# A change to a kernel

A Trainium2 kernel in Tile. Each change is traced through the code before it is run; then its result is given, and at the end why.

## The inputs

From the reference program:

~~~python
D_MODEL = 2048
BATCH = 1
SEQ = 256
DEPTH = 2
N_MIXERS = 2
N_CONF = (DEPTH + 1) // 2
N_MAMBA = DEPTH // 2
CONF_KERNEL = 31
D_FF = 4 * D_MODEL
MB_EXPAND = 2
D_INNER = MB_EXPAND * D_MODEL
MB_HEADDIM = 64
MB_HEADS = D_INNER // MB_HEADDIM
MB_GROUPS = 8
MB_HPG = MB_HEADS // MB_GROUPS
MB_STATE = 128
MB_CONV = 4
MB_CHUNK = 128
MB_CONV_CH = D_INNER + 2 * MB_GROUPS * MB_STATE
MB_IN_COLS = 2 * D_INNER + 2 * MB_GROUPS * MB_STATE + MB_HEADS
EPS = 1e-6
kernel_name = "hybrid_conformer_conv_mamba2_ssd_adaln"
_drawn_inputs = setup_inputs
def setup_inputs(seed: int = 0) -> dict:
    key = jax.random.key(seed)
    ks = jax.random.split(key, 32)
    f32 = jnp.float32
    def nrm(k, shape, scale):
        return jax.random.normal(k, shape, f32) * scale
    dt0 = jnp.exp(jax.random.uniform(ks[20], (N_MAMBA, MB_HEADS), f32, np.log(1e-3), np.log(1e-1)))
    dt_bias = dt0 + jnp.log(-jnp.expm1(-dt0))
    a_log = jnp.log(jax.random.uniform(ks[21], (N_MAMBA, MB_HEADS), f32, 1.0, 16.0))
    return {
        "x": nrm(ks[0], (BATCH, SEQ, D_MODEL), 1.0),
        "c": nrm(ks[1], (BATCH, D_MODEL), 1.0),
        "w_mod": nrm(ks[2], (DEPTH, D_MODEL, 6 * D_MODEL), 0.5 * D_MODEL ** -0.5),
        "b_mod": nrm(ks[3], (DEPTH, 6 * D_MODEL), 0.02),
        "norm_mix_g": 1.0 + nrm(ks[4], (DEPTH, D_MODEL), 0.02),
        "norm_mlp_g": 1.0 + nrm(ks[5], (DEPTH, D_MODEL), 0.02),
        "final_norm_g": 1.0 + nrm(ks[6], (D_MODEL,), 0.02),
        "cf_w_pw1": nrm(ks[7], (N_CONF, D_MODEL, 2 * D_MODEL), D_MODEL ** -0.5),
        "cf_b_pw1": nrm(ks[8], (N_CONF, 2 * D_MODEL), 0.02),
        "cf_w_dw": nrm(ks[9], (N_CONF, CONF_KERNEL, D_MODEL), CONF_KERNEL ** -0.5),
        "cf_b_dw": nrm(ks[10], (N_CONF, D_MODEL), 0.02),
        "cf_ln_g": 1.0 + nrm(ks[11], (N_CONF, D_MODEL), 0.02),
        "cf_ln_b": nrm(ks[12], (N_CONF, D_MODEL), 0.02),
        "cf_w_pw2": nrm(ks[13], (N_CONF, D_MODEL, D_MODEL), D_MODEL ** -0.5),
        "cf_b_pw2": nrm(ks[14], (N_CONF, D_MODEL), 0.02),
        "mb_w_in": nrm(ks[15], (N_MAMBA, D_MODEL, MB_IN_COLS), D_MODEL ** -0.5),
        "mb_conv_w": nrm(ks[16], (N_MAMBA, MB_CONV, MB_CONV_CH), MB_CONV ** -0.5),
        "mb_conv_b": nrm(ks[17], (N_MAMBA, MB_CONV_CH), 0.02),
        "mb_dt_bias": dt_bias,
        "mb_a_log": a_log,
        "mb_d": 1.0 + nrm(ks[18], (N_MAMBA, MB_HEADS), 0.02),
        "mb_norm_g": 1.0 + nrm(ks[19], (N_MAMBA, D_INNER), 0.02),
        "mb_w_out": nrm(ks[22], (N_MAMBA, D_INNER, D_MODEL), D_INNER ** -0.5),
        "mlp_w1": nrm(ks[23], (DEPTH, D_MODEL, D_FF), D_MODEL ** -0.5),
        "mlp_w2": nrm(ks[24], (DEPTH, D_FF, D_MODEL), D_FF ** -0.5),
    }
def setup_inputs(seed=0):
    import zlib
    import numpy as np
    out = dict(_drawn_inputs(seed))
    spreads = {}
    factors = {'norm_mix_g': 6.126,
     'norm_mlp_g': 4.384,
     'final_norm_g': 7.93,
     'cf_b_pw1': 8.0,
     'cf_b_dw': 6.936,
     'cf_ln_g': 8.0,
     'cf_ln_b': 8.0,
     'cf_b_pw2': 8.0,
     'mb_conv_b': 54.687,
     'mb_d': 64.0,
     'mb_norm_g': 64.0}
    for name, (base, spread) in spreads.items():
        noise = np.random.default_rng([zlib.crc32(name.encode()), seed]).standard_normal(out[name].shape)
        drawn = base * np.exp(spread * noise) if base else spread * noise
        out[name] = __import__('jax').numpy.asarray(drawn.astype(out[name].dtype))
    for name, factor in factors.items():
        out[name] = (out[name] * factor).astype(out[name].dtype)
    return out
~~~

## The kernel

This version passes the check below. Parts that the changes do not touch are left out, as marked.

~~~python
import numpy as np
from contextlib import ExitStack, nullcontext
import concourse.bass as bass
import concourse.tile as tile
from concourse import mybir
from concourse.masks import make_identity
F32 = mybir.dt.float32
F32R = mybir.dt.float32r
AF = mybir.ActivationFunctionType
ALU = mybir.AluOpType
PSUM = bass.MemoryType.PSUM
DRAM = bass.MemoryType.DRAM
P = 128
T = 256
D = 2048
NT = D // P
FF = 8192
TAPS = 31
HEADS = 64
GROUPS = 8
Q = 128
EPS = 1e-6
NEG = -1.0e30
SH1, SC1, G1, SH2, SC2, G2 = range(6)
def spread(n, slots):
    return [(i + 1) * n // slots - i * n // slots for i in range(slots)]
AHEAD, AHEAD_IN, AHEAD_OUT = 150, 200, 300
# ... lines 28 to 47 stand in the diff
    ("b_pw1", 32), ("w_dw", 16 * TAPS), ("b_dw", 16), ("ln_g", 16), ("ln_b", 16), ("b_pw2", 16),
    ("conv_w", 48 * 4), ("conv_b", 48), ("d_skip", 32), ("norm_g", 32), ("dt_bias", 1), ("a_log", 1),
]
OFF = {}
_o = 0
for _n, _w in _FIELDS:
    OFF[_n] = _o
# ... lines 55 to 62 left out
def layout(inp):
# ... lines 64 to 86 left out
    wm = a["w_mod"].reshape(2, D, 6, NT, P)
# ... lines 88 to 91 left out
    diag = np.zeros((DIAG, P, PE_TAPS, P), f)
# ... lines 93 to 112 left out
def lag(n):
    for _ in range(n):
        yield
class Trunk:
# ... lines 117 to 120 left out
        self.big = pool("big", bufs=1)
        self.wp = pool("wp", bufs=1)
        self.tp = pool("tp", bufs=2)
        self.mm = pool("mm", bufs=6, space=PSUM)
        self.ms = pool("ms", bufs=2, space=PSUM)
        self.dr = pool("dr", bufs=1, space=DRAM)
        self.uid = 0
        self.jobs = []
        self.todo = []
        self.ahead = AHEAD
        self.ring, self.rings = 0, ("wm", "hid", "hid")
        self.mod = {}
        self.rows_left = []
# ... lines 134 to 136 left out
    def nm(self, s):
        self.uid += 1
        return f"{s}_{self.uid}"
    def t(self, tag, shape, dt=F32, bufs=None):
        kw = {} if bufs is None else {"bufs": bufs}
        return self.tp.tile(shape, dt, tag=tag, name=self.nm(tag), **kw)
    def b(self, tag, shape, dt=F32, bufs=4):
        return self.big.tile(shape, dt, tag=tag, name=self.nm(tag), bufs=bufs)
    def bank(self, pool, tag):
        return pool.tile([P, 512], F32, tag=tag, name=self.nm(tag))
    def col(self, field, i, n=1):
        o = OFF[field] + i
        return self.par[:, o:o + n]
    def const(self, name, shape):
        return self.one.tile(shape, F32, tag=name, name=name)
    def prologue(self):
# ... lines 153 to 155 left out
        scb = self.const("scb", [P, D])
        self.scb = scb
        self.ones = self.const("ones", [P, P])
# ... lines 159 to 164 left out
        for i in range(4):
            ps = self.bank(self.mm, "mm")
# ... lines 167 to 170 left out
        self.ident = self.const("ident", [P, P])
# ... lines 172 to 176 left out
        self.eps = self.const("eps", [P, 1])
# ... lines 178 to 182 left out
    def mod_tile(self, layer, seg, kg):
        key = (layer, seg, kg)
        if key not in self.mod:
            self.mod[key] = self.one.tile([P, 4], F32, tag=f"mod{layer}{seg}{kg}",
                                          name=f"mod{layer}{seg}{kg}")
        return self.mod[key]
    def gemv(self, layer, seg, ct, parts=((0, 4),)):
        nc = self.nc
        self.ring += 1
        tag = self.rings[self.ring % len(self.rings)]
        w = self.b(tag, [P, D], bufs=4 if tag == "hid" else 2)
        self.stream(w, self.a["wmT"][layer, seg, ct])
        g, i = divmod(ct, 4)
        m = self.mod_tile(layer, seg, g)
        if (layer, seg, g) in PE_GROUPS:
            if i == 0:
                self.row_sums = self.bank(*self.side)
            for t in range(4):
                kt = 4 * i + t
                self.pe = nc.tensor.matmul(
                    self.row_sums[32 * t:32 * t + 32, :], lhsT=self.scol[:, kt:kt + 1].broadcast_to([P, 32]),
# ... lines 204 to 215 stand in the diff
    def columns(self):
        nc = self.nc
        ps, row, m, layer, seg, g, _ = self.rows_left.pop(0)
        with self.tc.issue_after(self.pe):
            for j in range(4):
                nc.tensor.matmul(ps[:, j:j + 1], lhsT=row[:, j * P:(j + 1) * P], rhs=self.sel[:, :1],
                                 start=j == 0, stop=True, skip_group_check=True)
        nc.scalar.copy(out=m, in_=ps[:, :4])
        self.mod_done(layer, seg, g)
    def mod_done(self, layer, seg, kg, i0=0, i1=4):
# ... lines 226 to 237 stand in the diff
        for _ in range(n):
            if self.jobs:
                self.gemv(*self.jobs.pop(0))
        for v in self.rows_left:
            v[-1] += 1
        if self.rows_left and self.rows_left[0][-1] > WAIT:
            self.columns()
    def need(self, layer, *segs, kg=3):
        while any(j[0] == layer and j[1] in segs and j[2] < 4 * kg + 4 for j in self.jobs):
# ... lines 247 to 272 stand in the diff
        wh, wl = w
        if single:
            mm(bank, wh[:, k, cs], x[:, t, :T], start=start, stop=False)
            mm(bank, wh[:, k, cs], x[:, t, T:], start=False, stop=False)
            mm(bank, wl[:, k, cs], x[:, t, :T], start=False, stop=stop)
# ... lines 278 to 294 stand in the diff
                    for k in range(2):
                        t = 2 * i + k
                        self.products(banks[j], hl, rhs[g], k, t, cs, single, g == 0 and t == 0, g == 3 and t == 3)
                    if g == 3 and i == 1:
                        evac(j, [banks[j]] if single else [banks[j][:, T:], banks[j][:, :T]])
                    if j % 2:
                        self.step()
    def block_t(self, src, rhs, evac):
        banks = [self.bank(self.mm, "mm") for _ in range(2)]
        mm = self.nc.tensor.matmul
        for g in range(4):
            w = self.load_w(src[g])
            with self.tc.high_priority(self.ahead):
                parts = self.split_w(w)
            for i, (wh, wl) in enumerate(parts):
                last = g == 3 and i == 1
                order = [(q, k) for q in range(2) for k in range(2)] if last else [
                    (q, k) for k in range(2) for q in range(2)]
                for q, k in order:
# ... lines 314 to 316 left out
                    mm(banks[q], lhsT=hi, rhs=wh[:, k, :], start=g == 0 and t == 0, stop=False)
                    mm(banks[q], lhsT=hi, rhs=wl[:, k, :], start=False, stop=False)
                    mm(banks[q], lhsT=lo, rhs=wh[:, k, :], start=False, stop=g == 3 and t == 3)
                    if last and k:
                        evac(q, banks[q])
                self.step()
                self.step()
    def step(self):
        while self.todo:
            try:
# ... lines 327 to 342 stand in the diff
                        for k in range(2):
                            t = 2 * i + k
                            self.products(o, hl, x, k, t, slice(j * P, (j + 1) * P), True,
                                          g == 0 and t == 0 and j < 2, g == 3 and t == 3)
                        if g == 3 and i == 1 and j >= 2:
                            for q in (j - 2, j):
                                evac(b, q, [banks[b][j - 2][:, (q // 2) * T:(q // 2 + 1) * T]])
    def total(self, parts):
        if len(parts) == 1:
            return parts[0]
        s = self.t("lo", [P, T], bufs=2)
        self.nc.scalar.copy(out=s, in_=parts[0])
        self.nc.vector.tensor_add(s, parts[1], s)
        return s
    def split_x(self, dst, t, src, bias=None):
        nc = self.nc
        hi, lo = dst[:, t, :T], dst[:, t, T:]
        if bias is None:
            self.hi = nc.scalar.copy(out=hi, in_=src).ins
            ins = nc.vector.tensor_tensor(out=lo, in0=src, in1=hi.bitcast(F32), op=ALU.subtract)
        else:
            self.hi = nc.scalar.activation(out=hi, in_=src, func=AF.Identity, bias=bias).ins
            ins = nc.vector.scalar_tensor_tensor(out=lo, in0=src, scalar=bias, in1=hi.bitcast(F32),
                                                 op0=ALU.add, op1=ALU.subtract)
        return ins.ins
    def rstd_bcast(self, sums, n):
        nc = self.nc
        r = self.rstd_cols(sums, n)
        dg = self.t("diag", [P, 2, P], bufs=1)
        nc.vector.tensor_tensor(out=dg, in0=self.ident.rearrange("p (o k) -> p o k", o=1).broadcast_to([P, 2, P]),
                                in1=r.rearrange("p (q o) -> p q o", o=1).broadcast_to([P, 2, P]), op=ALU.mult)
        ps = self.bank(self.ms, "ms")[:, :T]
        nc.tensor.matmul(ps, lhsT=self.ones, rhs=dg.rearrange("p q k -> p (q k)"), start=True, stop=True)
        return ps
    def rstd_cols(self, sums, n):
        nc = self.nc
        ps = self.bank(self.ms, "ms")
# ... lines 380 to 387 left out
    def spread(self, r):
        nc = self.nc
        dg = self.t("diag", [P, 2, P], bufs=1)
        ps = self.bank(self.ms, "ms")
        for q in range(2):
            nc.vector.tensor_scalar_mul(out=dg[:, q, :], in0=self.ident, scalar1=r[:, q:q + 1])
            nc.tensor.matmul(ps[:, q * P:(q + 1) * P], lhsT=self.ones, rhs=dg[:, q, :], start=True, stop=True)
        return ps[:, :T]
    def square_sum(self, sums, src, fold=True):
# ... lines 397 to 400 left out
        sq = self.t("sq" if sums else "ssum", [P, T], bufs=4 if sums else 1)
        nc.scalar.activation(out=sq, in_=src, func=AF.Square)
        return sums + [sq]
    def modulate(self, r, layer, sc, sh, g):
        ug = self.b("u", [P, 4, 2 * T], F32R)
        for t in range(4):
            m = self.t("nrm", [P, T], bufs=2)
            self.nc.vector.scalar_tensor_tensor(
                out=m, in0=self.h[g][:, t, :], scalar=self.mod_tile(layer, sc, g)[:, t:t + 1],
                in1=r, op0=ALU.mult, op1=ALU.mult)
            self.split = self.split_x(ug, t, m, self.mod_tile(layer, sh, g)[:, t:t + 1])
        return ug
    def conformer(self):
        nc, a = self.nc, self.a
        ss = []
        for g in range(4):
            sq = self.b("acc", [P, 4, T], bufs=5)
            for t in range(4):
                nc.scalar.activation(out=sq[:, t, :], in_=self.h[g][:, t, :], func=AF.Square)
                ss.append(sq[:, t, :])
        ps = self.bank(self.ms, "ms")[:, :T]
        for i, v in enumerate(ss):
# ... lines 423 to 429 stand in the diff
        vpad = [v[:, 4 * T + i * W:4 * T + (i + 1) * W] for v in room for i in range(3)]
        for v in vpad:
            nc.gpsimd.memset(v[:, :TAPS - 1], 0.0)
        dd = [self.b("acc", [P, 4, T], bufs=5) for _ in range(4)]
        st = {"m0": None, "sq": [], "sums": None}
        def vectors(g, t0, t1):
            for t in range(t0, t1):
                m = self.t("nrm", [P, T], bufs=2)
                nc.vector.scalar_tensor_tensor(
                    out=m, in0=self.h[g][:, t, :], scalar=self.mod_tile(0, SC1, g)[:, t:t + 1],
                    in1=r, op0=ALU.mult, op1=ALU.mult)
                nc.scalar.activation(out=u[g][:, t, :], in_=m, func=AF.Identity,
                                     bias=self.mod_tile(0, SH1, g)[:, t:t + 1])
        def glu(ct, bank):
            with self.tc.high_priority(AHEAD_GLU):
                sg = self.t("a", [P, T], bufs=3)
                st["gate"] = nc.scalar.activation(out=sg, in_=bank[:, T:], func=AF.Sigmoid,
                                                  bias=self.col("b_pw1", NT + ct)).ins
                nc.vector.scalar_tensor_tensor(out=vpad[ct % 12][:, TAPS - 1:], in0=bank[:, :T],
                                               scalar=self.col("b_pw1", ct), in1=sg, op0=ALU.add, op1=ALU.mult)
        def conv(ct):
            vp = vpad[ct % 12]
            few = ct >= NT - DIAG
# ... lines 453 to 461 stand in the diff
                i = ct - (NT - DIAG)
                part = (self.bank(self.mm, "mm") if i else self.bank(self.ms, "ms"))[:, :T]
                with self.tc.issue_after(self.pe):
                    for k in range(PE_TAPS):
                        nc.tensor.matmul(part, lhsT=diag[i][:, k, :], rhs=vp[:, k:k + T], start=k == 0,
                                         stop=k == PE_TAPS - 1)
            wide = products(four("wh"), k0)
            for k in range(k0 + 4, k1, 4):
                nc.vector.tensor_add(wide, wide, products(four("wl"), k))
            for k in range(k1, TAPS):
                o = wide[:, k % 4, :]
                nc.vector.scalar_tensor_tensor(out=o, in0=vp[:, k:k + T], scalar=self.col("w_dw", ct * TAPS + k),
                                               in1=o, op0=ALU.mult, op1=ALU.add)
            if few:
                nc.vector.tensor_add(wide[:, 0, :], part, wide[:, 0, :])
            nc.vector.tensor_add(wide[:, :2, :], wide[:, :2, :], wide[:, 2:, :])
            y = wide[:, 0, :]
            nc.vector.tensor_add(y, y, wide[:, 1, :])
            return y
        def close(ct, y):
            d = dd[ct // 4][:, ct % 4, :]
            if ct == 0:
                ps = self.bank(self.ms, "ms")
                with self.tc.issue_after(self.pe):
# ... lines 486 to 495 stand in the diff
                st["sums"] = self.bank(self.ms, "ms")
            with self.tc.issue_after(self.pe):
                for e in range(2):
                    for j in range(4):
                        nc.tensor.matmul(st["sums"][32 * j:32 * j + 32, e * T:(e + 1) * T], lhsT=self.ones[:, :32],
                                         rhs=st["sq"][4 * g + j][e], start=g == 0 and e == 0, stop=g == 2,
                                         skip_group_check=True)
        def native(blocks, done, pump=None, hook=None):
            banks = [[self.bank(self.mm, "mm") for _ in range(2)] for _ in blocks]
            ws = [None] * len(blocks)
            def load(i, g):
                ws[i] = self.load_w(a["pw1"][blocks[i], g])
            def products(i, g, t0, t1):
                b, w = blocks[i], ws[i]
                order = [(j, t) for t in range(t0, t1) for j in range(4)] if g == 0 else [
                    (j, t) for j in (0, 2, 1, 3) for t in range(t0, t1)]
                for j, t in order:
                    o = banks[i][j % 2][:, (j // 2) * T:(j // 2 + 1) * T]
                    self.pe = nc.tensor.matmul(o, lhsT=w[:, t, j * P:(j + 1) * P], rhs=u[g][:, t, :],
                                               start=g == 0 and t == 0 and j < 2, stop=g == 3 and t == 3,
                                               skip_group_check=True).ins
                    if g == 3 and t == 3 and j >= 2:
                        done(2 * b + j - 2, banks[i][j - 2])
            if len(blocks) == 1:
                for g in range(4):
                    if hook and g == 2:
                        hook()
                    load(0, g)
                    self.pump(pump(g))
                    products(0, g, 0, 4)
# ... lines 526 to 555 stand in the diff
        pump = lambda g: next(rate)
        y = conv(0)
        native([FIRST], glu, pump=pump, hook=lambda: close(0, y))
        ct = 1
        for b in range(FIRST + 1, 8):
            for _ in range(3):
                close(ct, conv(ct))
                ct += 1
            if b >= 6:
                moments(b - 6)
            if b == 7:
                self.rings = ("wm", "hid")
                diag = []
                for i in range(DIAG):
                    diag.append(self.b("hid", [P, PE_TAPS, P]))
                    self.stream(diag[i], a["diag"][i])
            native([b], glu, pump=pump)
        with self.tc.issue_after(st["gate"]):
            nc.scalar.activation(out=self.t("rcol", [P, 2])[:, :1], in_=self.eps, func=AF.Sqrt)
        moments(2)
        while ct < NT:
            close(ct, conv(ct))
            ct += 1
# ... lines 579 to 590 stand in the diff
                    self.pe = nc.tensor.matmul(ps[:, e * T:(e + 1) * T], lhsT=self.ones, rhs=st["sq"][i][e], start=False,
                                               stop=i == NT - 1, skip_group_check=True).ins
            mean, var, msq = (self.t("a", [P, T], bufs=3) for _ in range(3))
            nc.vector.tensor_scalar_mul(out=mean, in0=ps[:, :T], scalar1=1.0 / D)
            nc.scalar.activation(out=msq, in_=ps[:, :T], func=AF.Square, scale=1.0 / D)
# ... lines 596 to 648 stand in the diff
        h = lambda j: self.h[b][:, j, :]
        if "acc" in st:
            for j in range(4):
                nc.vector.scalar_tensor_tensor(out=h(j), in0=st["acc"][b][:, j, :], scalar=g(j), in1=h(j),
                                               op0=ALU.mult, op1=ALU.add)
        def evac(j, parts):
            with self.tc.high_priority(AHEAD_CHAIN if b == 3 else 0):
                for v in parts:
                    nc.vector.scalar_tensor_tensor(out=h(j), in0=v, scalar=g(j), in1=h(j), op0=ALU.mult, op1=ALU.add)
                st["ss"] = self.square_sum(st["ss"], h(j), fold=b < 3 or j < 2)
            if after:
                after(4 * b + j, h(j))
        return evac
    def into_acc(self, st, b, first):
        nc = self.nc
        def evac(j, parts):
# ... lines 665 to 673 left out
    def mlp(self, layer, ss, pump=None, after=None, first=None):
        nc, a = self.nc, self.a
        with self.tc.high_priority(AHEAD_CHAIN):
            r = self.rstd_bcast(ss, D)
        u = []
        st = {"acc": [None] * 4, "ss": []}
        gate = lambda b: self.mod_tile(layer, G2, b)
        self.sq_row = self.t("mom", [P, 2, 4], bufs=1)
        def make(g):
            self.need(layer, SC2, SH2, kg=g)
            with self.tc.high_priority(0 if g else AHEAD_CHAIN):
                u.append(self.modulate(r, layer, SC2, SH2, g))
            return u[g]
        for c in range(4):
            hid = [None] * 4
            def act(b, j, parts):
                if hid[b] is None:
                    self.rings = ("wm",)
                    hid[b] = self.b("hid", [P, 4, 2 * T], F32R)
                s = self.total(parts)
                q = self.t("a", [P, T], bufs=3)
                if len(parts) == 1:
                    nc.scalar.activation(out=q, in_=s, func=AF.Relu)
                    s = q
                    nc.vector.tensor_mul(q, q, q)
                else:
                    nc.vector.scalar_tensor_tensor(out=q, in0=s, scalar=0.0, in1=s, op0=ALU.max, op1=ALU.mult)
                self.split_x(hid[b], j, q)
            if c == 0:
                self.outer([a["w1"][layer, b] for b in range(OPEN)], make, act, first or (lambda g: 0))
                if layer == 1:
                    self.todo.append(self.to_rows())
            for b in range(0 if c else OPEN, 4):
                self.block(a["w1"][layer, 4 * c + b], u, lambda j, parts, b=b: act(b, j, parts), pump=pump)
            if layer == 1:
                for b in range(4):
                    self.block_t(a["w2"][layer, c, b], hid, self.into_rows(b, c == 3))
                continue
            for b in range(4):
                if c == 3:
                    self.need(layer, G2)
                ev = self.into_h(st, b, gate, after) if c == 3 else self.into_acc(st, b, c == 0)
                self.block(a["w2"][layer, c, b], hid, ev, pump=pump, single=c == 3 and b == 3)
        return st["ss"]
    def to_rows(self):
        nc = self.nc
        self.need(1, G2)
        self.ht = [self.b("wm", [P, D], bufs=2) for _ in range(2)]
        for b in range(4):
            for q in range(2):
                ps = self.bank(self.ms, "ms")
                for j in range(4):
                    nc.tensor.transpose(ps[:, j * P:(j + 1) * P], self.h[b][:, j, q * Q:(q + 1) * Q], self.ident)
                nc.scalar.copy(out=self.ht[q][:, b * 512:(b + 1) * 512], in_=ps)
                yield from lag(2)
        self.gate_row, self.fg_row = [], []
        for i in range(2):
            v = self.b("h", [P, 2, 512])
# ... lines 732 to 742 stand in the diff
            v = self.b("h", [P, 2, 512])
            src = self.a["fg"][:, i * 1024:(i + 1) * 1024]
            nc.scalar.dma_start(out=v.rearrange("p k n -> p (k n)"), in_=src.broadcast_to([P, 1024]))
            self.fg_row += [v[:, 0, :], v[:, 1, :]]
    def into_rows(self, b, last):
        nc = self.nc
        def evac(q, bank):
            h = self.ht[q][:, b * 512:(b + 1) * 512]
            v = self.t("t2", [P, 512], bufs=3)
            nc.vector.tensor_mul(v, bank, self.gate_row[b])
            if not last:
                nc.gpsimd.tensor_tensor(out=h, in0=h, in1=v, op=ALU.add)
                return
            nc.vector.tensor_add(h, h, v)
            nc.scalar.activation(out=v, in_=h, func=AF.Square, accum_out=self.sq_row[:, q, b:b + 1])
            nc.vector.tensor_mul(h, h, self.fg_row[b])
        return evac
    def mamba(self, ss):
# ... lines 761 to 776 left out
        def item(i, parts):
# ... lines 778 to 784 left out
            if k < 6:
                vp = self.xpad[self.nxp % 5]
# ... lines 787 to 802 left out
        def causal(cur, g, k, vp):
# ... lines 804 to 806 left out
            nc.scalar.activation(out=y, in_=vp[:, :T], func=AF.Identity, scale=self.col("conv_w", ch * 4),
                                 bias=self.col("conv_b", ch))
            for q in range(1, 4):
                ins = nc.vector.scalar_tensor_tensor(out=y, in0=vp[:, q:q + T], scalar=self.col("conv_w", ch * 4 + q),
# ... lines 811 to 817 left out
        self.ahead = AHEAD_IN
# ... lines 819 to 822 left out
        self.ahead = AHEAD_OUT
        st = {"acc": [None] * 4, "ss": []}
        gate = lambda b: self.mod_tile(1, G1, b)
        rate = iter(RATE_OUT)
        pump = lambda g: next(rate)
# ... lines 828 to 835 left out
        self.ahead = AHEAD
        return st["ss"]
    def time_steps(self, u):
# ... lines 839 to 843 left out
        for i in range(2):
            s8 = slice(8 * i, 8 * i + 8)
            wh = self.wp.tile([P, 8, P], F32R, tag="wh", name=self.nm("wh"), bufs=3)
            wl = self.wp.tile([P, 8, P], F32R, tag="wl", name=self.nm("wl"), bufs=3)
# ... lines 848 to 857 left out
        slots = iter(range(8))
# ... lines 859 to 899 left out
        ps = self.bank(self.ms, "ms")
        for i, src in enumerate((dt[:, :Q], dt[:, Q:], wend, ac[:, :Q], ac[:, Q:])):
# ... lines 902 to 907 left out
    def scores(self, g, c):
# ... lines 909 to 923 left out
        for q, m in enumerate(c["sco"]):
            src = self.ac_d[h0:h0 + 8, q * Q:(q + 1) * Q]
            nc.gpsimd.dma_start(out=m, in_=src.rearrange("(o h) l -> o h l", o=1).broadcast_to([P, 8, Q]))
        for q, m in enumerate(c["sco"]):
# ... lines 928 to 930 left out
            for r in range(8):
                if r in (0, 4):
                    yield from lag(3)
                nc.scalar.activation(out=m[:, r, :], in_=m[:, r, :], func=AF.Exp,
                                     bias=self.nac[:, q, h0 + r:h0 + r + 1])
# ... lines 936 to 938 left out
    def scan(self, g, c):
# ... lines 940 to 963 left out
        for f in range(2):
            src = self.eac_d[h0:h0 + 8, :].rearrange("(j f) l -> f j l", f=2)[f:f + 1]
# ... lines 966 to 988 left out
    def gated(self, g, c):
# ... lines 990 to 992 left out
        sq = z
# ... lines 994 to 1004 left out
        for j in range(4):
            nc.vector.scalar_tensor_tensor(out=dst[:, j, :], in0=y[:, j, :], scalar=self.col("norm_g", 4 * g + j),
                                           in1=rs, op0=ALU.mult, op1=ALU.mult)
            if g < 4:
                self.split_x(self.out_hl[g], j, dst[:, j, :])
            if j == 1:
                yield from lag(3)
    def late_split(self):
        for g in range(4, 8):
            self.out_hl[g] = self.b("u", [P, 4, 2 * T], F32R)
            for j in range(4):
                self.split_x(self.out_hl[g], j, self.late[g][:, j, :])
                if j % 2:
                    yield
    def run(self, out):
        nc = self.nc
        ss = self.conformer()
        self.queue_mod(0, G2)
        self.queue_mod(1, SC1, SH1, *LATER)
# ... lines 1024 to 1030 stand in the diff
        nc.vector.reciprocal(r, r)
        for i in range(2):
            for q in range(2):
                v = self.ht[q][:, i * 1024:(i + 1) * 1024]
                if q:
                    nc.scalar.mul(out=v, in_=v, mul=r[:, q:q + 1])
                else:
                    nc.vector.tensor_scalar_mul(out=v, in0=v, scalar1=r[:, q:q + 1])
# ... lines 1039 to 1055 left out
~~~

## The check

Each version is built for the chip and then run in the instruction-level simulator with its race detector on. The run must end, and the outputs must be finite and agree with the reference within bounds. A version can fail by a data race, a semaphore race, a deadlock, NaN or inf, wrong values, a read of memory that it has not written, or a refusal by the build. The simulator fills memory that was never written with NaN and refuses most reads of bytes that still belong to an earlier tile. Tile gives a tile its slot at its first write; tiles of one tag take their slots in the order in which the code first writes them, while other ready work may be reordered; a deadlock over slots is found when the kernel is built.

## Change 1, to the kernel above

~~~diff
--- before.py
+++ after.py
@@ -28,20 +28,19 @@
 AHEAD_EMPTY = 60
 AHEAD_GLU, AHEAD_CHAIN, AHEAD_NORM = 40, 400, 200
 LATER = (G1, SC2, SH2, G2)
-RATE_PW1 = spread(12, 20)
-BETWEEN = 6
-RATE_PW2 = [1, 1, 1, 1, 1, 1, 1, 1, 1, 1, 2, 1, 2, 1, 0, 0]
-CHANGE = (0, SC2, 2)
-RATE_OPEN = [1, 0, 1, 2, 2, 1, 1, 1, 1, 0, 1, 1]
+RATE_PW1 = spread(4, 20)
+BETWEEN = 8
+RATE_PW2 = [2, 2, 2, 2] + spread(16, 12)
+RATE_OPEN = [1, 1, 2, 1, 1, 2, 1, 2, 1, 0, 0, 0]
+RATE_LAST = spread(8, 12)
 RATE_MLP = spread(80, 116) + [0] * 50
 RATE_OUT = spread(24, 32)
 FIRST = 3
 OPEN = 3
 ACT_TAPS = 24
 DIAG, PE_TAPS, FEW_TAPS = 2, 13, 12
-EARLY = [(0, G1, g) for g in range(4)] + [
-    (0, SC2, 0), (0, SH2, 0), (0, SC2, 1), (0, SH2, 1), (0, SH2, 2), CHANGE, (0, SH2, 3), (0, SC2, 3)]
-PE_GROUPS = {(0, G1, g) for g in range(4)} | {(0, SC2, 0), CHANGE, (0, SH2, 3)}
+EARLY = [(0, G1, g) for g in range(4)] + [(0, s, g) for g in range(4) for s in (SC2, SH2)]
+PE_GROUPS = {(0, G1, g) for g in range(4)} | {(0, SC2, 0), (0, SH2, 0), (0, SH2, 3)}
 WAIT = 3
 _FIELDS = [
     ("c", 16), ("b_mod", 192), ("norm_mix_g", 32), ("norm_mlp_g", 32), ("final_g", 16),
@@ -204,12 +203,12 @@
                     rhs=w[:, t * 512:(t + 1) * 512], start=i == 0, stop=i == 3, skip_group_check=True).ins
             if i == 3:
                 row = self.t("t2", [P, 512], bufs=3)
-                with self.tc.issue_after(self.act) if self.act else nullcontext():
+                with self.tc.issue_after(self.act):
                     nc.scalar.copy(out=row, in_=self.row_sums)
                 self.rows_left.append([self.row_sums, row, m, layer, seg, g, 0])
             return
-        nc.vector.scalar_tensor_tensor(out=w, in0=w, scalar=1.0, in1=self.scb, op0=ALU.mult,
-                                       op1=ALU.mult, accum_out=m[:, i:i + 1])
+        self.sum = nc.vector.scalar_tensor_tensor(out=w, in0=w, scalar=1.0, in1=self.scb, op0=ALU.mult,
+                                                  op1=ALU.mult, accum_out=m[:, i:i + 1]).ins
         for i0, i1 in parts:
             if i + 1 == i1:
                 self.mod_done(layer, seg, g, i0, i1)
@@ -226,12 +225,17 @@
         nc = self.nc
         m = self.mod_tile(layer, seg, kg)[:, i0:i1]
         n = i1 - i0
-        nc.gpsimd.tensor_tensor(out=m, in0=m, in1=self.col("b_mod", (layer * 6 + seg) * NT + 4 * kg + i0, n),
-                                op=ALU.add)
+        b = self.col("b_mod", (layer * 6 + seg) * NT + 4 * kg + i0, n)
+        g = self.col("norm_mix_g" if seg == SC1 else "norm_mlp_g", layer * NT + 4 * kg + i0, n)
+        if (layer, seg, kg) in ((0, SC1, 3), (0, SH1, 3)):
+            nc.vector.tensor_add(m, m, b)
+            if seg == SC1:
+                nc.vector.scalar_tensor_tensor(out=m, in0=m, scalar=1.0, in1=g, op0=ALU.add, op1=ALU.mult)
+            return
+        nc.gpsimd.tensor_tensor(out=m, in0=m, in1=b, op=ALU.add)
         if seg in (SC1, SC2):
-            g = "norm_mix_g" if seg == SC1 else "norm_mlp_g"
             nc.gpsimd.tensor_scalar(out=m, in0=m, scalar1=1.0, scalar2=1.0, op0=ALU.add, op1=ALU.mult)
-            nc.gpsimd.tensor_tensor(out=m, in0=m, in1=self.col(g, layer * NT + 4 * kg + i0, n), op=ALU.mult)
+            nc.gpsimd.tensor_tensor(out=m, in0=m, in1=g, op=ALU.mult)
     def queue_mod(self, layer, *segs):
         self.jobs += [(layer, s, ct) for s in segs for ct in range(NT)]
     def pump(self, n):
@@ -247,26 +251,25 @@
             self.pump(1)
         while any(v[3] == layer and v[4] in segs and v[5] <= kg for v in self.rows_left):
             self.columns()
-    def first(self, layer, seg, g):
-        take = lambda j: j[0] == layer and j[1] == seg and j[2] // 4 == g
-        self.jobs = [j for j in self.jobs if take(j)] + [j for j in self.jobs if not take(j)]
     def stream(self, dst, src):
         self.tc.keep_in_program_order(self.nc.sync.dma_start(out=dst, in_=src))
     def load_w(self, src):
         w = self.wp.tile([P, 4, 512], F32, tag="w32", name=self.nm("w32"), bufs=3)
         self.stream(w, src)
         return w
-    def split_w(self, w):
-        nc = self.nc
-        out = []
-        for i in range(2):
-            s = slice(2 * i, 2 * i + 2)
-            wh = self.wp.tile([P, 2, 512], F32R, tag="wh", name=self.nm("wh"), bufs=3)
-            wl = self.wp.tile([P, 2, 512], F32R, tag="wl", name=self.nm("wl"), bufs=3)
+    def split_half(self, w, i, hi_after=None, lo_after=None):
+        nc = self.nc
+        s = slice(2 * i, 2 * i + 2)
+        wh = self.wp.tile([P, 2, 512], F32R, tag="wh", name=self.nm("wh"), bufs=3)
+        wl = self.wp.tile([P, 2, 512], F32R, tag="wl", name=self.nm("wl"), bufs=3)
+        after = lambda v: self.tc.issue_after(v) if v else nullcontext()
+        with after(hi_after):
             nc.scalar.copy(out=wh, in_=w[:, s, :])
+        with after(lo_after):
             nc.vector.tensor_tensor(out=wl, in0=w[:, s, :], in1=wh.bitcast(F32), op=ALU.subtract)
-            out.append((wh, wl))
-        return out
+        return wh, wl
+    def split_w(self, w, done=()):
+        return list(done) + [self.split_half(w, i) for i in range(len(done), 2)]
     def products(self, bank, w, x, k, t, cs, single, start, stop):
         def mm(out, lhsT, rhs, **kw):
             self.pe = self.nc.tensor.matmul(out, lhsT=lhsT, rhs=rhs, skip_group_check=True, **kw).ins
@@ -278,17 +281,16 @@
         else:
             mm(bank, wh[:, k, cs], x[:, t, :], start=start, stop=False)
             mm(bank[:, T:], wl[:, k, cs], x[:, t, :T], start=False, stop=stop)
-    def block(self, src, rhs, evac, pump=None, single=False, ahead=None, there=()):
+    def block(self, src, rhs, evac, pump=None, single=False, ahead=None):
         banks = [self.bank(self.mm, "mm") for _ in range(4)]
         if single:
             banks = [v[:, :T] for v in banks]
         for g in range(4):
-            w, parts = there[g] if g < len(there) else (self.load_w(src[g]), None)
+            w = self.load_w(src[g])
             if pump:
                 self.pump(pump(g))
-            if parts is None:
-                with self.tc.high_priority(self.ahead if ahead is None else ahead):
-                    parts = self.split_w(w)
+            with self.tc.high_priority(self.ahead if ahead is None else ahead):
+                parts = self.split_w(w)
             for i, hl in enumerate(parts):
                 for j in range(4):
                     cs = slice(j * P, (j + 1) * P)
@@ -327,16 +329,17 @@
                 return next(self.todo[0])
             except StopIteration:
                 self.todo.pop(0)
-    def outer(self, srcs, make, evac, pump):
+    def outer(self, srcs, make, evac, pump, there=()):
+        there = list(there)
         banks = [[self.bank(self.mm, "mm") for _ in range(2)] for _ in srcs]
         for g in range(4):
             x = make(g)
             for b, src in enumerate(srcs):
-                w = self.load_w(src[g])
+                w, done = there.pop(0) if there else (self.load_w(src[g]), ())
                 with self.tc.issue_after(self.split):
                     self.pump(pump(g))
                 with self.tc.high_priority(self.ahead):
-                    parts = self.split_w(w)
+                    parts = self.split_w(w, done)
                 for i, hl in enumerate(parts):
                     for j in (0, 2, 1, 3):
                         o = banks[b][j % 2][:, (j // 2) * T:(j // 2 + 1) * T]
@@ -423,7 +426,6 @@
             nc.tensor.matmul(ps, lhsT=self.ones, rhs=v, start=i == 0, stop=i == NT - 1)
         r = self.t("t2", [P, T], bufs=3)
         nc.scalar.activation(out=r, in_=ps, func=AF.Sqrt, scale=1.0 / D, bias=self.eps)
-        nc.vector.reciprocal(r, r)
         room = [self.b("u", [P, 8 * T]) for _ in range(4)]
         u = [v[:, :4 * T].rearrange("p (k t) -> p k t", k=4) for v in room]
         W = T + TAPS - 1
@@ -453,9 +455,10 @@
             k0, k1 = (PE_TAPS, PE_TAPS + FEW_TAPS) if few else (0, ACT_TAPS)
             def products(p4, k):
                 for q in range(4):
-                    nc.scalar.activation(out=p4[:, q, :], in_=vp[:, k + q:k + q + T], func=AF.Identity,
-                                         scale=self.col("w_dw", ct * TAPS + k + q),
-                                         bias=self.col("b_dw", ct) if k + q == k0 else 0.0)
+                    st["tap"] = nc.scalar.activation(
+                        out=p4[:, q, :], in_=vp[:, k + q:k + q + T], func=AF.Identity,
+                        scale=self.col("w_dw", ct * TAPS + k + q),
+                        bias=self.col("b_dw", ct) if k + q == k0 else 0.0).ins
                 return p4
             four = lambda tag: self.wp.tile([P, 4, T], F32, tag=tag, name=self.nm("taps"), bufs=3)
             if few:
@@ -486,10 +489,11 @@
                     nc.tensor.matmul(ps[:, :T], lhsT=self.ones, rhs=y, start=True, stop=True)
                 st["m0"] = self.t("ssum", [P, T], bufs=1)
                 nc.scalar.mul(out=st["m0"], in_=ps[:, :T], mul=1.0 / P)
-            nc.vector.tensor_sub(d, y, st["m0"])
+            self.sub = nc.vector.tensor_sub(d, y, st["m0"]).ins
             tag = (("sq", 4), ("lo", 2), ("nrm", 2))[0 if ct // 4 % 2 == 0 else 1 + ct % 2]
             sq = self.t(tag[0], [P, T], bufs=tag[1])
-            nc.scalar.activation(out=sq, in_=d, func=AF.Square)
+            with self.tc.high_priority(AHEAD_CHAIN if ct == NT - 1 else 0):
+                self.act = nc.scalar.activation(out=sq, in_=d, func=AF.Square).ins
             st["sq"].append((d, sq))
         def moments(g):
             if g == 0:
@@ -526,30 +530,32 @@
                 return
             def vec(g, t):
                 for s in (SC1, SH1):
-                    self.gemv(0, s, 4 * g + t, ((0, 2), (2, 3), (3, 4)) if g == 3 else ((0, 4),))
-            for t in range(4):
-                vec(0, t)
-            vectors(0, 0, 4)
-            for g in range(3):
+                    self.gemv(0, s, 4 * g + t, ((0, 2), (2, 3), (3, 4)) if g == 3 else ((0, 2), (2, 4)))
+            for g in range(4):
+                vec(g, 0)
+                vec(g, 1)
+                if g == 0:
+                    with self.tc.issue_after(self.sum):
+                        nc.vector.reciprocal(r, r)
+                vectors(g, 0, 2)
+                load(0, g)
+                vec(g, 2)
+                load(1, g)
+                if g < 3:
+                    vec(g, 3)
+                load(2, g)
                 for i in range(3):
-                    load(i, g)
-                    products(i, g, 0, 4)
-                    if i < 2:
-                        vec(g + 1, i)
-                if g < 2:
-                    for t in (2, 3):
-                        vec(g + 1, t)
-                    vectors(g + 1, 0, 4)
-            vectors(3, 0, 2)
-            vec(3, 2)
+                    products(i, g, 0, 2)
+                if g < 3:
+                    vectors(g, 2, 4)
+                    for i in range(3):
+                        products(i, g, 2, 4)
             vectors(3, 2, 3)
-            for i in range(3):
-                load(i, 3)
             vec(3, 3)
             vectors(3, 3, 4)
-            for t0, t1 in ((0, 2), (2, 3), (3, 4)):
+            for t in (2, 3):
                 for i in range(3):
-                    products(i, 3, t0, t1)
+                    products(i, 3, t, t + 1)
         native(list(range(FIRST)), glu)
         self.jobs += [(l, s, 4 * g + i) for l, s, g in EARLY for i in range(4)]
         rate = iter(RATE_PW1)
@@ -579,12 +585,11 @@
             if ct == NT - 1:
                 rows = self.t("t2", [P, 2 * T], bufs=3)
                 nc.scalar.copy(out=rows, in_=st["sums"])
+        tap, d15 = st["tap"], self.sub
         ps = self.bank(self.mm, "mm")
         with self.tc.issue_after(self.pe):
             nc.tensor.matmul(ps, lhsT=self.sel, rhs=rows, start=True, stop=False, skip_group_check=True)
-        there = [(self.load_w(a["pw2"][0, g]), None) for g in range(3)]
-        with self.tc.high_priority(AHEAD):
-            there[0] = there[0][0], self.split_w(there[0][0])
+        there = [self.load_w(a["pw2"][b, 0]) for b in range(3)]
         with self.tc.high_priority(AHEAD_CHAIN):
             for i in range(12, NT):
                 for e in range(2):
@@ -596,53 +601,61 @@
             nc.vector.scalar_tensor_tensor(out=var, in0=ps[:, T:], scalar=1.0 / D, in1=msq, op0=ALU.mult,
                                            op1=ALU.subtract)
             nc.vector.tensor_scalar_max(out=var, in0=var, scalar1=0.0)
-            nc.scalar.activation(out=var, in_=var, func=AF.Sqrt, bias=self.eps)
-            nc.vector.reciprocal(var, var)
+            root = nc.scalar.activation(out=var, in_=var, func=AF.Sqrt, bias=self.eps).ins
+            d = dd[0][:, 0, :]
+            nc.vector.tensor_sub(d, d, mean)
+            recip = nc.vector.reciprocal(var, var).ins
             wide = lambda v: v.rearrange("p (o l) -> p o l", o=1).broadcast_to([P, 4, T])
             v = []
-        for g in range(4):
-            with self.tc.high_priority(AHEAD_CHAIN if g == 0 else AHEAD_NORM):
+        def normed(g):
+            with self.tc.high_priority(AHEAD_NORM if g else AHEAD_CHAIN):
                 vg = self.b("u", [P, 4, 2 * T], F32R)
                 if g:
-                    nc.vector.tensor_sub(dd[g], dd[g], wide(mean))
-                    nc.vector.tensor_mul(dd[g], dd[g], wide(var))
+                    with self.tc.issue_after(recip):
+                        nc.vector.tensor_sub(dd[g], dd[g], wide(mean))
+                        nc.vector.tensor_mul(dd[g], dd[g], wide(var))
                 for t in range(4):
                     ct, d = 4 * g + t, dd[g][:, t, :]
                     if not g:
-                        nc.vector.tensor_sub(d, d, mean)
+                        if t:
+                            nc.vector.tensor_sub(d, d, mean)
                         nc.vector.tensor_mul(d, d, var)
-                    silu = nc.scalar.activation(out=d, in_=d, func=AF.Silu, scale=self.col("ln_g", ct),
-                                                bias=self.col("ln_b", ct)).ins
-                    last = self.split_x(vg, t, d)
+                    st["silu"] = nc.scalar.activation(out=d, in_=d, func=AF.Silu, scale=self.col("ln_g", ct),
+                                                      bias=self.col("ln_b", ct)).ins
+                    self.split = self.split_x(vg, t, d)
                 if g == 0:
                     self.act = self.hi
                 v.append(vg)
-        with self.tc.issue_after(silu):
-            nc.scalar.activation(out=self.t("rcol", [P, 2])[:, :1], in_=self.eps, func=AF.Sqrt)
+        normed(0)
+        with self.tc.high_priority(AHEAD_CHAIN):
+            half = self.split_half(there[0], 0, tap, d15)
         self.side = self.ms, "ms"
         with self.tc.issue_after(self.pe):
             self.pump(BETWEEN)
         self.rings = ("wm", "hid", "hid")
         rate = iter(RATE_PW2)
-        def pump(g):
-            with self.tc.issue_after(last):
-                self.pump(next(rate))
-            return 0
-        st = {"ss": []}
+        pump = lambda g: next(rate)
+        res = {"ss": []}
         gate = lambda b: self.mod_tile(0, G1, b)
-        for b in range(4):
-            self.need(0, G1, kg=b)
-            gb = self.t("gb", [P, 4], bufs=2)
-            nc.gpsimd.tensor_tensor(out=gb, in0=gate(b), in1=self.col("b_pw2", 4 * b, 4), op=ALU.mult)
-            with self.tc.issue_after(self.act):
-                for j in range(4):
-                    hj = self.h[b][:, j, :]
-                    nc.scalar.activation(out=hj, in_=hj, func=AF.Identity, bias=gb[:, j:j + 1])
-            self.block(a["pw2"][b], v, self.into_h(st, b, gate), pump=pump, single=True, there=() if b else there)
-        self.first(*CHANGE)
-        with self.tc.issue_after(self.pe):
-            self.pump(4)
-        return st["ss"]
+        def make(g):
+            if g:
+                normed(g)
+            if g == 3:
+                with self.tc.issue_after(st["silu"]):
+                    nc.scalar.activation(out=self.t("rcol", [P, 2])[:, :1], in_=self.eps, func=AF.Sqrt)
+                self.need(0, G1)
+                for b in range(4):
+                    gb = self.t("gb", [P, 4], bufs=2)
+                    nc.gpsimd.tensor_tensor(out=gb, in0=gate(b), in1=self.col("b_pw2", 4 * b, 4), op=ALU.mult)
+                    for j in range(4):
+                        hj = self.h[b][:, j, :]
+                        nc.scalar.activation(out=hj, in_=hj, func=AF.Identity, bias=gb[:, j:j + 1])
+            return v[g]
+        into = [self.into_h(res, b, gate) for b in range(4)]
+        self.outer([a["pw2"][b] for b in range(3)], make, lambda b, j, parts: into[b](j, parts), pump,
+                   there=[(there[0], [half]), (there[1], ()), (there[2], ())])
+        self.block(a["pw2"][3], v, into[3], pump=pump, single=True)
+        return res["ss"]
     def into_h(self, st, b, gate, after=None):
         nc = self.nc
         g = lambda j: gate(b)[:, j:j + 1]
@@ -732,11 +745,13 @@
             for k in range(2):
                 ps = self.bank(self.ms, "ms")
                 m = self.mod_tile(1, G2, 2 * i + k)
-                for j in range(4):
-                    dg = self.t("diag", [P, P], bufs=1)
-                    nc.vector.tensor_scalar_mul(out=dg, in0=self.ident, scalar1=m[:, j:j + 1])
-                    nc.tensor.matmul(ps[:, j * P:(j + 1) * P], lhsT=self.ones, rhs=dg, start=True, stop=True)
-                    yield
+                dg = self.t("t2", [P, 4, P], bufs=3)
+                nc.vector.tensor_tensor(
+                    out=dg, in0=self.ident.rearrange("p (o k) -> p o k", o=1).broadcast_to([P, 4, P]),
+                    in1=m.rearrange("p (j o) -> p j o", o=1).broadcast_to([P, 4, P]), op=ALU.mult)
+                yield from lag(3)
+                nc.tensor.matmul(ps, lhsT=self.ones, rhs=dg.rearrange("p j k -> p (j k)"), start=True, stop=True)
+                yield
                 nc.scalar.copy(out=v[:, k, :], in_=ps)
                 self.gate_row.append(v[:, k, :])
         for i in range(2):
@@ -1024,7 +1039,8 @@
         rate, first = iter(RATE_MLP), iter(RATE_OPEN)
         ss = self.mlp(0, ss, pump=lambda g: next(rate), first=lambda g: next(first))
         ss = self.mamba(ss)
-        self.mlp(1, ss, pump=lambda g: 1)
+        last = iter(RATE_LAST)
+        self.mlp(1, ss, pump=lambda g: 1, first=lambda g: next(last))
         r = self.t("rcol", [P, 2])
         nc.vector.reduce_sum(out=r, in_=self.sq_row, axis=mybir.AxisListType.X)
         nc.scalar.activation(out=r, in_=r, func=AF.Sqrt, scale=1.0 / D, bias=self.eps)
~~~

### Trace

1. Hunks in diff order.
- Constants: `RATE_PW1 = spread(4, 20)`, `BETWEEN = 8`, `RATE_PW2`, `RATE_OPEN`, `RATE_LAST`, `EARLY`, `PE_GROUPS`; these fix when the modulation gemvs run.
- `gemv`: drops the guard on `self.act`, and names `self.sum`.
- `mod_done`: two groups move from gpsimd to vector.
- `first` is removed; `split_w` is divided into `split_half` (tags `wh`, `wl`).
- `block` loses `there`; `outer` gains it.
- `conformer`: the reciprocal of `r` moves into `native`; `st["tap"]`, `self.sub` and `self.act` are set; the `native` loop is reordered.
- `pw2`: three blocks go through `outer` with `make`, one through `block`; `normed`; tags `u`, `w32`, `gb`, `rcol`.
- `to_rows`: one `t2` tile [P, 4, P] replaces four `diag` tiles.
- `run`: `RATE_LAST` feeds the last `mlp`.

2. Is `self.act` set before its unguarded use? `RATE_PW1` is 1 at indices 4, 9, 14 and 19. The `i == 3` row copy of group (0, G1, 0) is therefore traced at index 19, the last `pump(g)` of block 7. `close(0, y)` ran in the hook of block 3 and set `self.act`, and closes 1 to 12 followed. The name exists.

3. Does each rate iterator last? `native([b])` runs for b = 3 to 7 with 4 pumps each, 20 in all. `outer` over 3 blocks pumps 12 times and `block` 4 times, so 16, against `[2,2,2,2]` plus 12 entries. `RATE_OPEN` and `RATE_LAST` have 12 entries for 4 × 3 pumps. All suffice.

4. Is `r` used before its reciprocal? It now follows `vec(0, 1)` and precedes `vectors(0, 0, 2)`, the first reader. `self.sum` is set by the vector branch of `gemv`, which SC1 and SH1 take, not being in `PE_GROUPS`. Partial finishing at `(0, 2), (2, 4)` covers columns 0-1 before they are read and 2-3 after `vec(g, 3)`. For g = 3 the parts are (0,2), (2,3), (3,4), and `vectors(3, 2, 3)` follows `vec(3, 2)`. The values are present in time.

5. How many `ms` banks do the PE groups hold at once? `self.ms` has `bufs=2`. A PE group takes `self.row_sums = self.bank(*self.side)` at i == 0. At i == 3 it appends that same bank to `rows_left`, and `columns` later writes `ps[:, j:j + 1]` and copies `ps[:, :4]`. The bank is therefore held until its `columns` has run.

6. Jobs by hand. `EARLY` starts with G1 groups 0 to 3 (16 jobs), then SC2 0, SH2 0. Four jobs go in the native phase: G1 group 0 complete, its counter 1 after that pump. Then `self.side = self.ms, "ms"` and `self.pump(BETWEEN)` with 8 jobs: G1 group 1 takes the first `ms` bank of this series and G1 group 2 the second. Counters afterwards: group 0 at 2, group 1 at 1, group 2 at 1. `WAIT` is 3, so no `columns` is traced.

7. First pumps of `outer`.
- Pump 0 (rate 2): G1 group 3, i = 0 and 1. Its bank is the third `ms` tile. Counters: 3, 2, 2. No `columns`.
- Pump 1 (rate 2): G1 group 3, i = 2 and 3. Counters: group 0 at 4, so `columns` runs for group 0, whose bank came through the earlier `side`. Groups 1 and 2 still keep theirs.
- Pump 2 (rate 2): SC2 group 0, i = 0 and 1, in `PE_GROUPS`, so a fourth `ms` tile. Group 1 reaches 4 and its `columns` is traced after these gemvs.
- Pump 3: SC2 0 ends; then `columns` of group 2.

8. Could the scheduler move `columns` of group 1 ahead of the third tile's first write, since ready work may be reordered? `columns` opens `with self.tc.issue_after(self.pe)`, and `gemv` assigns `self.pe = nc.tensor.matmul(...)` for each of its four matmuls. In pump 2 the latest `self.pe` is the last matmul of SC2 0, i = 1. It writes the fourth `ms` tile. So the column matmuls of group 1 carry an ordering edge behind that matmul.

9. Following the chain:
- the fourth tile (SC2 0) cannot be first written before the third (G1 group 3) of the same tag;
- the third needs a slot held by group 1 or group 2;
- group 1's bank is released only after its column matmuls and the copy that reads them;
- those matmuls sit behind the SC2 0 matmul into the fourth tile;
- group 2's `columns` is traced in pump 3, behind a still later SC2 0 matmul.
Neither slot can come free. The Trainium skill's PSUM page gives eight banks per partition, and `mm` with 6 and `ms` with 2 account for all of them, so no spare bank exists.

10. Might something drain the rows sooner? `self.need(0, G1)` would call `columns`, but it stands in `make` under `g == 3`, far behind pump 2. Inside `pump` the test on `rows_left` runs once per pump, after its gemvs, so the 8 jobs of `BETWEEN` cannot flush themselves. Earlier `ms` users (`st["sums"]`, the diag part of conv 14) only use slots before this and free none of these two.

11. Does the same accounting condemn the passing code? There `spread(12, 20)` ran G1 groups 0 to 2 before `side` became `ms`. `BETWEEN = 6` then ran G1 group 3 and half of SC2 0: two `ms` banks. The next PE group, `CHANGE`, stood eight jobs or more later in the queue, with the pumps between at 1 job each, giving both `columns` time to be traced. Two held banks fit two slots; the change makes it three and four.

12. Remaining places. `t2` has 3 slots: rows of groups 0, 1 and 2 fill them, and group 3's row waits on `columns` of group 0, whose edge is to a group 3 matmul that does not itself need the row; alone that would not close a cycle. The three `there` loads take the three `w32` slots and are consumed in order by `outer`. In `to_rows`, [P, 4, P] in F32 is 2048 bytes, equal to other `t2` tiles, and one matmul of 512 columns fills one bank. The vector adds of `mod_done` have SBUF operands only.

13. Weighing: operands, rates and first writes of the new names hold up on these lines. The `ms` slots form a cycle fixed by program order and the `issue_after` edges, so it is met on every schedule and before any value exists. The forecast is a deadlock over slots, found while the kernel is built.

Verdict before the run: it deadlocks (chance of passing: 5 in 100).

### Result

The version deadlocked.

~~~text
DeadlockException: Deadlock detected!
Tile ms_287_1931 (needed by I-1932, InstMatmult from kernel.py::201) is waiting for a slot of tag 'ms' of pool 'ms' (bufs=2); all of that tag's slots are held by ms_269_1869, ms_275_1897.
Tile mm_285_1927 (needed by I-2110, InstMatmult from kernel.py::275) is waiting for a slot of tag 'mm' of pool 'mm' (bufs=6); all of that tag's slots are held by mm_139_886, mm_280_1922, mm_281_1923, mm_282_1924, mm_283_1925, mm_284_1926.
Tile wm_307_2163 (needed by I-2164, InstDMACopy from kernel.py::255) is waiting for a slot of tag 'wm' of pool 'big' (bufs=2); all of that tag's slots are held by wm_286_1928, wm_292_2000.
If the tiles on a line above must be live at the same time, raise bufs= for their tag or give some of them another tag.
  line 1068, in kernel: with _tile.TileContext(nc) as tc:
~~~

## Trying a fix

Steps 6 to 9 found it: `ms_269_1869` and `ms_275_1897` are G1 groups 1 and 2, `ms_287_1931` is group 3. `mm_139_886` is likely group 0's bank, also kept by a late `columns`. A repair can trace the drains before the next open.

~~~diff
--- before.py
+++ after.py
@@ -196,4 +196,6 @@
         if (layer, seg, g) in PE_GROUPS:
             if i == 0:
+                while len(self.rows_left) > 1:
+                    self.columns()
                 self.row_sums = self.bank(*self.side)
             for t in range(4):
~~~

At most one finished group stays held when another opens, so two `ms` slots suffice. Group 0 drains as G1 group 2 opens, before `outer` needs its sixth `mm` bank. Each drained row is already copied, and `self.pe` then names a matmul of an earlier group, so its edge points backward. The jobs, rates and groups of the change stay. A race or wrong value hidden by the deadlock is the remaining risk; the slot counts recounted by hand leave it small. Chance of passing: 85 in 100.

The patched version passed the check.

The run confirms that the patched version builds and agrees with the reference; it was not run on a chip. Which group held the `mm` bank is a guess at left-out lines. The patch cures the fault for the check and keeps the change's rates, `EARLY` and `PE_GROUPS`. It gives up some of the distance that `WAIT` leaves between a row copy and its column matmuls. One reason given before the run is too narrow: when SC2 0 opens, `self.pe` names a matmul of `products` in `outer`, not one of an earlier group. That matmul is also traced before SC2 0 opens, so the edge still points backward.

## Why change 1 failed

A PE group's row bank comes free only after its `columns()`, which holds the bank's last accesses. Groups 1 and 2 held both `ms` slots when group 3 opened, and `issue_after(self.pe)` put both releases behind matmuls into SC2 0's bank, which cannot be first written before group 3's. When releases stand behind later opens in this way, only as many finished groups may wait as leave a slot for the next one. The two slots come from the code and the message, and first writes in code order from the description of the check. Before the change, `BETWEEN = 6` left G1 group 3 and SC2 0 alone on `ms`.

On a chip. The build stops while the instructions are being ordered, so no program exists and nothing reaches a chip.

The trace in hindsight. The forecast was right. Steps 5 to 9 decided it and hold.

Step 11 is false in "the pumps between at 1 job each": the old `RATE_PW2` holds ten 1s, then 2, 1, 2, 1, 0, 0, summing to 16. From the end of `BETWEEN` 18 jobs precede `CHANGE`, so it ran only through `self.first(*CHANGE)`. The conclusion there stands.

Group 0's bank in steps 6 and 7 rests on a `self.side` set in left-out lines. The trace did not list the `mm` wait on that bank. It named no second fault, and the patched version showed none.

To carry over. When a change moves more jobs into one pump, count the pool slots taken before the deferred releasing instructions are traced, and check whether an ordering edge such as `issue_after` puts that release behind a later tile of the same tag.
